# A change to a kernel

A Trainium2 kernel in Tile for eight cores. Each change is traced through the code before it is run; then its result is given, and at the end why.

## The inputs

From the reference program:

~~~python
D_MODEL = 1024
BATCH = 1
SEQ = 1024
DEPTH = 1
PLE_DIM = 256
D_MIX = D_MODEL
GDN_HEADS = 4
GDN_DK = 128
GDN_DV = 128
GDN_QK_W = GDN_HEADS * GDN_DK
GDN_V_W = GDN_HEADS * GDN_DV
GDN_CONV = 4
GDN_CHUNK = 64
CONF_CH = D_MIX - GDN_V_W
CONF_WIDTH = 31
N_GROUPS = 8
EXPERTS_PER_GROUP = 8
N_EXPERTS = N_GROUPS * EXPERTS_PER_GROUP
TOP_K = 2
D_EXPERT = 256
MOE_BLOCK = 128
EPS = 1e-6
IN_COLS = 2 * GDN_QK_W + 2 * GDN_V_W + 2 * GDN_HEADS + 2 * CONF_CH
kernel_name = 'hybrid_gdn_conformer_hmoe_block'
_drawn_inputs = setup_float32
def setup_float32(seed: int = 0) -> dict:
    key = jax.random.key(0)
    ks = jax.random.split(key, 24)
    f32 = jnp.float32
    def nrm(k, shape, scale):
        return jax.random.normal(k, shape, f32) * scale
    def gain(k, shape):
        return 1.0 + 0.05 * jax.random.normal(k, shape, f32)
    dt = jnp.exp(jax.random.uniform(ks[5], (DEPTH, GDN_HEADS), f32, np.log(1e-3), np.log(1e-1)))
    return {
        'x': nrm(ks[0], (BATCH, SEQ, D_MODEL), 1.0),
        'p': nrm(ks[1], (DEPTH, BATCH, SEQ, PLE_DIM), 1.0),
        'g_mix': gain(ks[2], (DEPTH, D_MODEL)),
        'w_in': nrm(ks[3], (DEPTH, D_MODEL, IN_COLS), D_MODEL ** -0.5),
        'w_conv_qkv': nrm(ks[4], (DEPTH, GDN_CONV, 2 * GDN_QK_W + GDN_V_W), GDN_CONV ** -0.5),
        'a_log': jnp.log(jax.random.uniform(ks[6], (DEPTH, GDN_HEADS), f32, 1.0, 16.0)),
        'dt_bias': dt + jnp.log(-jnp.expm1(-dt)),
        'g_gdn_out': gain(ks[7], (DEPTH, GDN_DV)),
        'b_glu': nrm(ks[8], (DEPTH, 2 * CONF_CH), 0.02),
        'w_conv_dw': nrm(ks[9], (DEPTH, CONF_WIDTH, CONF_CH), CONF_WIDTH ** -0.5),
        'b_conv_dw': nrm(ks[10], (DEPTH, CONF_CH), 0.02),
        'ln_conv_g': gain(ks[11], (DEPTH, CONF_CH)),
        'ln_conv_b': nrm(ks[12], (DEPTH, CONF_CH), 0.02),
        'w_out': nrm(ks[13], (DEPTH, D_MIX, D_MODEL), D_MIX ** -0.5),
        'g_moe': gain(ks[14], (DEPTH, D_MODEL)),
        'w_group_router': nrm(ks[15], (DEPTH, D_MODEL, N_GROUPS), D_MODEL ** -0.5),
        'w_expert_router': nrm(ks[16], (DEPTH, D_MODEL, N_EXPERTS), D_MODEL ** -0.5),
        'w_up': nrm(ks[17], (DEPTH, N_EXPERTS, D_MODEL, 2 * D_EXPERT), D_MODEL ** -0.5),
        'w_down': nrm(ks[18], (DEPTH, N_EXPERTS, D_EXPERT, D_MODEL), D_EXPERT ** -0.5),
        'g_ple': gain(ks[19], (DEPTH, D_MODEL)),
        'w_ple_gate': nrm(ks[20], (DEPTH, D_MODEL, D_MODEL), D_MODEL ** -0.5),
        'w_ple_proj': nrm(ks[21], (DEPTH, PLE_DIM, D_MODEL), PLE_DIM ** -0.5),
        'g_final': gain(ks[22], (D_MODEL,)),
    }
def setup_float32(seed=0):
    import zlib
    import numpy as np
    out = dict(_drawn_inputs(seed))
    spreads = {}
    factors = {'b_glu': 3.714, 'ln_conv_b': 4.496, 'g_ple': 6.908}
    for name, (base, spread) in spreads.items():
        noise = np.random.default_rng([zlib.crc32(name.encode()), seed]).standard_normal(out[name].shape)
        drawn = base * np.exp(spread * noise) if base else spread * noise
        out[name] = __import__('jax').numpy.asarray(drawn.astype(out[name].dtype))
    for name, factor in factors.items():
        out[name] = (out[name] * factor).astype(out[name].dtype)
    return out
def setup_inputs():
    return {k: jnp.asarray(v).astype(jnp.bfloat16) for k, v in setup_float32(0).items()}
~~~

## The kernel

This version passes the check below. Parts that the changes do not touch are left out, as marked.

~~~python
import math
import concourse.bass as bass
from concourse import mybir
from concourse.masks import make_identity
from concourse.libnrt import PhysicalAddress, get_dma_mask_from_physical, logical_to_physical_core_id
A = mybir.AluOpType
F = mybir.ActivationFunctionType
X = mybir.AxisListType
f32 = mybir.dt.float32
bf = mybir.dt.bfloat16
u32 = mybir.dt.uint32
ALL = [list(range(8))]
EPS = 1e-6
CAP = 16
def input_shard_spec():
    h4 = ("core_a", "core_b")
    return {
        "w_conv_dw": (None, None, h4),
        "b_conv_dw": (None, h4),
    }
def kernel(tc, ins, outs):
    nc = tc.nc
    out = outs[0]
    V, S, G, T = nc.vector, nc.scalar, nc.gpsimd, nc.tensor
# ... lines 25 to 34 left out
    with P0c as P0, PSc as PS:
        def ps(tag="ps"):
            return PS.tile([128, 512], f32, name=tag, tag=tag, bufs=5 if tag == "ps" else 3)
        def psb(tag="ps"):
            return PS.tile([128, 1024], bf, name=tag + "b", tag=tag, bufs=5 if tag == "ps" else 3)
        def a2a(o, i, pat="R P S F -> S P R F", rep=False):
            with tc.collective(replica_groups=ALL, shared_outs=[o], sems=1) as cc:
                (recv,) = cc.sems
                if rep:
                    inc = cc.remote_dma_broadcast_einops(o, i, remote_sem=recv, repeat=pat)
                else:
                    inc = cc.remote_dma_broadcast_einops(o, i, remote_sem=recv, rearrange=pat)
                cc.wait_inc(recv, inc, acquire=[o])
        t = lambda n, s, d=bf: P0.tile(s, d, name=n)
        wpp = t("wpp", [128, 2, 1024])
# ... lines 50 to 53 left out
        po = t("po", [128, 256])
        mixc = t("mixc", [128, 8, 64])
        mixg = t("mixg", [128, 8, 64])
        ident = t("ident", [128, 128])
        vT = t("vT", [128, 24], f32)
# ... lines 59 to 69 left out
        pph = t("pph", [128, 1024])
        P1c = tc.sbuf_pool(name="p1", bufs=1)
        P1 = P1c.__enter__()
        q1 = lambda n, s, d=bf: P1.tile(s, d, name=n)
        f2 = lambda n: P1.tile([128, 512], f32, name=n, tag="f2", bufs=4)
        PEc = tc.sbuf_pool(name="pe", bufs=1, side="right")
        PE_ = PEc.__enter__()
        qe = lambda n, s, d=bf: PE_.tile(s, d, name=n)
        wo = q1("wo", [128, 8, 1024])
        xm = PE_.tile([128, 4, 1024], bf, name="xm", tag="xmdw")
        xh = qe("xh", [32, 1024])
        wi = qe("wi", [128, 6, 8, 128])
# ... lines 82 to 93 left out
        def ldw(b):
            nc.sync.dma_start(out=wi[:, b, :, :], in_=wik[:, :, bass.ds(hd * 128 + cols[b], 128)])
        S.dma_start(out=vA[0:8, :], in_=ins["g_mix"][0].rearrange("(k p) -> k p", p=128))
        for i in range(4):
            nc.sync.dma_start(out=xm[:, i, :], in_=x[bass.ds(j * 512 + 128 * i, 128), :])
        S.dma_start(out=wba[:], in_=wik[:, :, 2048:2056])
        S.dma_start(out=al4[:], in_=ins["a_log"][:, :].broadcast_to([128, 4]))
        S.dma_start(out=dt4[:], in_=ins["dt_bias"][:, :].broadcast_to([128, 4]))
# ... lines 102 to 128 left out
        def ldu(e):
            nc.sync.dma_start(out=wu[:, e], in_=wup[bass.ds(pid * 64 + 8 * e, 8)].rearrange("k p c -> p k c"))
        def sel(o, pat, op, base, cm, fill=0.0):
            G.affine_select(o, o, pattern=pat, compare_op=op, fill=fill, base=base, channel_multiplier=cm)
# ... lines 133 to 143 left out
        onef = q1("onef", [128, 128], f32)
# ... lines 145 to 148 left out
        jcol = q1("jcol", [128, 1], f32)
# ... lines 150 to 153 left out
        pv = psb("pf")
        T.transpose(pv[:, 0:8], vA[0:8, :], ident[0:8, 0:8])
        V.tensor_copy(gA[:, 0:8], pv[:, 0:8])
        n1 = qe("n1", [128, 8, 544])
        jk_ = lambda: P1.tile([128, 1024], bf, name="junk", tag="f2", bufs=4)
        def tr_x(src, P, c0, w):
            pt = psb()
            for k in range(8):
                T.transpose(pt[:, k * 128 : k * 128 + w], src[:, k * 128 : k * 128 + 128], ident[0:P, 0:P])
            V.tensor_tensor(
                n1[:, :, c0 : c0 + w],
                pt[:].rearrange("p (k t) -> p k t", k=8)[:, :, 0:w],
                gA[:, 0:8].unsqueeze(2).broadcast_to([128, 8, w]),
                A.mult,
            )
# ... lines 169 to 173 left out
        pba = ps("pf")
# ... lines 175 to 187 left out
        R = qe("R", [128, 544], f32)
        pR = ps("pf")
        for i in range(4):
            T.matmul(pR[:, 128 * i : 128 * i + 128], lhsT=onef[:], rhs=dR[:, i, :], start=True, stop=True)
        pRh = ps("pf")
        T.matmul(pRh[:, 0:32], lhsT=onef[0:32, :], rhs=dRh[:], start=True, stop=True)
        S.activation(R[:, 32:544], pR[:], F.Copy)
        S.activation(R[:, 0:32], pRh[:, 0:32], F.Copy)
        tri = q1("tri", [128, 128], f32)
        G.memset(tri[:], 1.0)
        t3 = tri[:].rearrange("p (b c) -> p b c", b=2)
        sel(t3, [[64, 2], [1, 64]], A.is_ge, 0, -1)
        sel(t3, [[-64, 2], [0, 64]], A.is_ge, 0, 1)
        kst = q1("kst", [128, 128], f32)
        G.memset(kst[:], 1.0)
        sel(kst[:], [[-1, 128]], A.is_gt, 0, 1)
        neg = q1("neg", [128, 128])
# ... lines 205 to 208 left out
        sbd = q1("sbd", [128, 128], f32)
        G.memset(sbd[:], 1.0)
        s3 = sbd[:].rearrange("p (b c) -> p b c", b=2)
        sel(s3, [[-64, 2], [-1, 64]], A.is_gt, 0, 1)
        sel(s3, [[64, 2], [0, 64]], A.is_ge, 63, -1)
        hsel = q1("hsel", [128, 2, 128], f32)
        G.memset(hsel[:], 0.0)
        G.memset(hsel[0:64, 0, :], 1.0)
        G.memset(hsel[64:128, 1, :], 1.0)
        lm = q1("lm", [128, 6, 128])
        G.memset(lm[:], 0.0)
        for li in range(6):
# ... lines 221 to 242 left out
        eg = sc[:, 24:40]
        sk, br2, sq, ngc = sc[:, 40:44], sc[:, 44:48], sc[:, 48:52], sc[:, 52:56]
        gt_ = f2("gt")
        gt = gt_[:].rearrange("p (i c) -> p i c", i=4)
        Dm = q1("Dm", [128, 512], f32)
        Dm3 = Dm[:].rearrange("p (i c) -> p i c", i=4)
        LT = q1("LT", [128, 4, 128])
# ... lines 250 to 254 left out
        vk = q1("vk", [128, 4, 256])
        kd = q1("kd", [128, 2, 4, 128])
# ... lines 257 to 259 left out
        bcv, ggo, bu, bgh = vB2[:, 0:1], vB2[:, 1:2], vB2[:, 2:3], vB2[:, 3:4]
# ... lines 261 to 263 left out
        fz = lambda n: P1.tile([128, 512], f32, name=n, tag="fz", bufs=3)
        wu = t("wu", [128, 8, 8, 512])
        wd = [None]
        def ldu(e):
            nc.sync.dma_start(out=wu[:, e], in_=wup[bass.ds(pid * 64 + 8 * e, 8)].rearrange("k p c -> p k c"))
        def ldd(e):
            nc.sync.dma_start(out=wd[0][:, e], in_=wdn[bass.ds(pid * 16 + 2 * e, 2)].rearrange("k p c -> p k c"))
        def ldue(es, src):
            for e in es:
                G.tensor_copy(wu[0:1, e, 0, 0:1], src)
            for e in es:
                ldu(e)
# ... lines 276 to 280 left out
        AT = q1("AT", [128, 2, 4, 128])
# ... lines 282 to 287 left out
        zs = q1("zs", [128, 512])
# ... lines 289 to 298 left out
        with tc.manual_schedule(engines={mybir.EngineType.PE, mybir.EngineType.DVE, mybir.EngineType.Activation}):
            class Fill:
                def __init__(self, items):
                    self.items, self.pos = items, 0
                def take(self, n):
                    while self.pos < len(self.items):
                        kind, fn = self.items[self.pos]
                        if kind and n <= 0:
                            return
                        n -= kind
                        fn()
                        self.pos += 1
            def mm8(b, hf, tile):
                c = slice(272 * hf, 272 * hf + 272)
                def one(k):
                    if k == 0:
                        tile[0] = ps("pf" if b else "ps")
                    T.matmul(tile[0][:, 0:272], lhsT=wi[:, b, k, :], rhs=n1[:, k, c], start=(k == 0), stop=(k == 7))
                return [(1, lambda k=k: one(k)) for k in range(8)]
            def rawev(b, hf, tile):
                c = slice(272 * hf, 272 * hf + 272)
                return lambda: V.tensor_tensor(raw[:, b, c], tile[0][:, 0:272], R[:, c], A.mult)
            pcs = {}
            def conv4m(b, i):
                if i == 0:
                    pcs[b] = ps("pf" if b else "ps")
                db = [1, 0, 2][b]
                T.matmul(pcs[b][:], lhsT=dq[:, 3 * i + db, :], rhs=raw[:, b, 29 + i : 29 + i + 512], start=(i == 0), stop=(i == 3))
            ths = {}
            def conv4t(b):
                ths[b] = f2("th")
                S.activation(ths[b][:], pcs[b][:], F.Tanh, scale=0.5)
            def conv4v(b):
                dst = vt[:] if b == 2 else kq[:, b, :]
                V.scalar_tensor_tensor(dst, ths[b][:], 1.0, pcs[b][:], A.add, A.mult)
            pvq = psb("pf")
# ... lines 335 to 358 left out
            for kind, fn in mm8(0, 0, tk[0]):
                fn()
            S.activation(bet, bet, F.Tanh, scale=0.5)
            for i in range(4):
                V.tensor_scalar(gt[:, i, :], tri[:], g[:, i : i + 1], None, A.mult)
            rawev(0, 0, tk[0])()
            tv = [[None], [None]]
            FL1 = Fill(mm8(2, 1, tv[1]) + mm8(2, 0, tv[0]))
            FL1.take(3)
# ... lines 368 to 372 left out
            for i in range(4):
                T.matmul(pD[:, 128 * i : 128 * i + 128], lhsT=kst[:], rhs=gt[:, i, :], start=True, stop=False)
                T.matmul(pD[:, 128 * i : 128 * i + 128], lhsT=ident[:], rhs=neg[:], start=False, stop=True)
            conv4v(0)
            S.activation(Dm[:], pD[:], F.Exp)
            k2 = P1.tile([128, 512], bf, name="k2", tag="kq2")
            V.tensor_tensor(k2[:], kT, kT, A.mult)
# ... lines 380 to 382 left out
            ptk = psb("pf")
            for i in range(4):
                T.transpose(ptk[:, 128 * i : 128 * i + 128], kT[:, 128 * i : 128 * i + 128], ident[:])
            k4 = ptk[:, 0:512].rearrange("p (i c) -> p i c", i=4)
            pk = ps()
            for i in range(4):
                T.matmul(pk[:, i : i + 1], lhsT=k2[:, 128 * i : 128 * i + 128], rhs=ones[:, 0:1], start=True, stop=True)
            pg = ps()
            T.matmul(pg[:, 0:4], lhsT=tri[:], rhs=g, start=True, stop=True)
            T.matmul(pg[:, 4:8], lhsT=sbd[:], rhs=g, start=True, stop=True)
            T.matmul(pg[:, 8:12], lhsT=hsel[:, 0, :], rhs=g, start=True, stop=True)
            T.matmul(pg[:, 12:16], lhsT=hsel[:, 1, :], rhs=g, start=True, stop=True)
            S.activation(eg, pg[:, 0:16], F.Exp)
# ... lines 396 to 400 left out
            for gp in range(2):
# ... lines 402 to 408 left out
                FL1.take(5 if gp else 4)
                pt0[gp] = psb()
                for i in (2 * gp, 2 * gp + 1):
                    T.transpose(pt0[gp][:, 128 * (i % 2) : 128 * (i % 2) + 128], Um[:, i, :], ident[:])
                S.activation(Tm[:, r].rearrange("p i c -> p (i c)"), pt0[gp][:, 0:256], F.Copy)
            for li in range(2, 6):
                G.tensor_tensor(Mb[:, li], LT[:], lm[:, li, :].unsqueeze(1).broadcast_to([128, 4, 128]), A.mult)
            G.tensor_tensor(dg[:], ident[:].unsqueeze(1).broadcast_to([128, 8, 128]), eg[:, 8:16].unsqueeze(2).broadcast_to([128, 8, 128]), A.mult)
            dE = P1.tile([128, 4, 128], bf, name="dE", tag="kq2")
            G.tensor_tensor(dE[:], ident[:].unsqueeze(1).broadcast_to([128, 4, 128]), eg[:, 0:4].unsqueeze(2).broadcast_to([128, 4, 128]), A.mult)
            V.tensor_scalar(ngc, eg[:, 0:4], -1.0, None, A.mult)
            FL1.take(99)
            rawev(2, 1, tv[1])()
            rawev(2, 0, tv[0])()
            tq_ = [[None], [None]]
            q0_ = mm8(1, 0, tq_[0])
            FL2 = Fill(mm8(1, 1, tq_[1]) + q0_[:2] + [(0, rawev(1, 1, tq_[1]))] + q0_[2:])
            def vkk(i):
                S.activation(vk[:, i, 128:256], k4[:, i, :], F.Copy, scale=ngc[:, i : i + 1])
            def vkv(i):
                S.activation(vk[:, i, 0:128], ptv[:, 128 * i : 128 * i + 128], F.Copy, scale=sq[:, i : i + 1])
            def kd1(i):
                S.activation(kd[64:128, 1, i, :], k4[64:128, i, :], F.Copy, scale=eg[64:128, 4 + i : 5 + i])
            for li in range(1, 6):
                pPs, pTs, pXs = {}, {}, {}
                for gp in range(2):
                    r = slice(2 * gp, 2 * gp + 2)
                    pPs[gp] = ps()
                    for ii in range(2):
                        i = 2 * gp + ii
                        T.matmul(pPs[gp][:, 128 * ii : 128 * ii + 128], lhsT=Mb[:, li, i, :], rhs=Tm[:, i, :], start=True, stop=True)
                    S.activation(nP[:, r, :].rearrange("p i c -> p (i c)"), pPs[gp][:, 0:256], F.Copy, scale=-1.0)
                if li in (3, 4, 5):
                    FL2.take(1 if li < 5 else 2)
                if li < 5:
                    for gp in range(2):
                        pTs[gp] = ps()
# ... lines 446 to 460 left out
                if li == 1:
                    conv4m(2, 0)
                    conv4m(2, 1)
                    vkk(0)
                    vkk(1)
                    V.tensor_tensor(kd[0:64, 0], k4[0:64], eg[0:64, 4:8].unsqueeze(2).broadcast_to([64, 4, 128]), A.mult)
                if li == 2:
                    conv4m(2, 2)
                    conv4m(2, 3)
                    vkk(2)
                    conv4t(2)
                    vkk(3)
                    conv4v(2)
                if li == 3:
                    FL2.take(3)
                    kd1(0)
                    kd1(1)
                    pvb = psb("pf")
                    T.transpose(pvb[:, 0:28], vB[0:28, :], ident[0:28, 0:28])
                    T.transpose(pvb[:, 64:96], vC[:], ident[0:32, 0:32])
# ... lines 481 to 485 left out
                if li == 4:
                    ptv = psb("pf")
                    for i in range(4):
                        T.transpose(ptv[:, 128 * i : 128 * i + 128], vt[:, 128 * i : 128 * i + 128], ident[:])
                    FL2.take(2)
                    kd1(2)
                    kd1(3)
                    vkv(0)
                if li == 5:
                    vkv(1)
                    vkv(2)
                    vkv(3)
            dwu = PE_.tile([128, 4096], bf, name="dwu", tag="xmdw")
            dw2 = dwu[:, 0:2048].rearrange("p (b g c) -> p b g c", b=2, g=16)
            u2 = dwu[:, 2048:3136].rearrange("p (b t) -> p b t", b=2)
            for hf in range(2):
# ... lines 502 to 506 left out
                )
            G.memset(u2[64:128, :, 543:544], 0.0)
            tg = {}
            def gev(hf):
                c = slice(272 * hf, 272 * hf + 272)
                tg[hf] = fz("tg")
                V.tensor_tensor(tg[hf][:, 0:272], tgt[hf][0][:, 0:272], R[:, c], A.mult)
                S.activation(tg[hf][:, 0:272], tg[hf][:, 0:272], F.Tanh, scale=0.5, bias=bgh)
            def uev(hf):
                c = slice(272 * hf, 272 * hf + 272)
                tu = fz("tu")
                V.tensor_tensor(tu[:, 0:272], tut[hf][0][:, 0:272], R[:, c], A.mult)
                S.activation(tu[:, 0:272], tu[:, 0:272], F.Identity, bias=bu)
                V.scalar_tensor_tensor(u[:, c], tg[hf][:, 0:272], 1.0, tu[:, 0:272], A.add, A.mult)
            tgt, tut = [[None], [None]], [[None], [None]]
            g1, u1, g0, u0 = mm8(4, 1, tgt[1]), mm8(3, 1, tut[1]), mm8(4, 0, tgt[0]), mm8(3, 0, tut[0])
            FL3 = Fill(
                g1 + u1[:3] + [(0, lambda: gev(1))] + u1[3:] + g0[:3] + [(0, lambda: uev(1))] + g0[3:]
                + u0[:3] + [(0, lambda: gev(0))] + u0[3:]
            )
            def mk_uw(gp):
                for i in (2 * gp, 2 * gp + 1):
                    pU = ps()
                    T.matmul(pU[:, 0:256], lhsT=Um[:, i, :], rhs=vk[:, i, :], start=True, stop=True)
                    if i % 2:
                        S.activation(uw[:, i, :], pU[:, 0:256], F.Copy, scale=br2[:, i : i + 1])
                    else:
                        V.tensor_scalar(uw[:, i, :], pU[:, 0:256], br2[:, i : i + 1], None, A.mult)
            def mk_AT(gp):
                for h in range(2):
                    pA = ps()
                    T.matmul(pA[:, 0:256], lhsT=ident[:], rhs=dg[:, 4 * h + 2 * gp : 4 * h + 2 * gp + 2, :], start=True, stop=False, skip_group_check=True)
                    for m in range(2):
                        i = 2 * gp + m
                        T.matmul(pA[:, 128 * m : 128 * m + 128], lhsT=uw[:, i, 128:256], rhs=kd[:, h, i, :], start=False, stop=(m == 1), skip_group_check=True)
                    dst = AT[:, h, 2 * gp : 2 * gp + 2, :].rearrange("p i c -> p (i c)")
                    if h:
                        V.tensor_copy(dst, pA[:, 0:256])
                    else:
                        S.activation(dst, pA[:, 0:256], F.Copy)
            pcv = ps("pf")
            def taps(lo, hi):
                for g_ in range(lo, hi):
                    for b in range(2):
                        T.matmul(pcv[64 * b : 64 * b + 64, :], lhsT=dw2[:, b, g_, :], rhs=u2[:, b, 2 + 2 * g_ : 514 + 2 * g_], start=(g_ == 0), stop=(g_ == 15), tile_position=(0, 64 * b))
            pks = {}
            def kdm(n):
                i, h = n // 2, n % 2
                pks[n] = ps()
                T.matmul(pks[n][:, 0:128], lhsT=kd[:, h, i, :], rhs=uw[:, i, 0:128], start=True, stop=(n == 0))
            def xfm(n):
                i, h = n // 2, n % 2
                pX1 = ps()
                T.matmul(pX1[:, 0:128], lhsT=AT[:, h, i, :], rhs=Xf[:, n, :], start=True, stop=True)
                S.activation(Xf[:, n + 1, :], pX1[:, 0:128], F.Copy)
            mk_uw(0)
            FL2.take(3)
            mk_uw(1)
            FL2.take(99)
            rawev(1, 0, tq_[0])()
# ... lines 567 to 569 left out
            FL3.take(2)
            mk_AT(1)
            kdm(1)
            for i in range(4):
                conv4m(1, i)
            conv4t(1)
            conv4v(1)
            q2 = P1.tile([128, 512], bf, name="q2", tag="kq2")
            for n in range(1, 8):
# ... lines 579 to 585 left out
                    pE = ps("pf")
                    T.matmul(pE[:], lhsT=ones[:], rhs=dE[:].rearrange("p i c -> p (i c)"), start=True, stop=True)
                    G.tensor_tensor(q2[:], qT, qT, A.mult)
                    pGq = ps("pf")
# ... lines 590 to 594 left out
                    pQ = ps("pf")
# ... lines 596 to 598 left out
                else:
                    FL3.take(3)
# ... lines 601 to 604 left out
            for n in range(8):
                T.matmul(pY[:, 64 * n : 64 * n + 64], lhsT=Xf[:, n, :], rhs=Qe[:, 64 * n : 64 * n + 64], start=True, stop=True)
            S.activation(Yt[:], pY[:], F.Copy)
            FL3.take(99)
            pz = ps("pf")
            for k in range(8):
                T.matmul(pz[:], lhsT=wi[:, 5, k, :], rhs=n1[:, k, 32:544], start=(k == 0), stop=(k == 7))
            zr = fz("zr")
            V.tensor_tensor(zr[:], pz[:], R[:, 32:544], A.mult)
            tz = fz("tz")
            uev(0)
            V.tensor_scalar(u[:, 0:32], u[:, 0:32], jcol[:], None, A.mult)
            S.activation(tz[:], zr[:], F.Tanh, scale=0.5)
            pl_ = S.preload_act_table_set("natural_log_exp_and_others")
# ... lines 619 to 623 left out
            pM = ps()
            T.matmul(pM[:], lhsT=e128[:], rhs=q2[:], start=True, stop=False)
            V.tensor_scalar(Sin[:], Sall[:, bass.ds(vsl, 1), :].rearrange("p a b -> p (a b)"), jcol[:], None, A.mult)
            for b in range(2):
                V.tensor_copy(u2[0:64, b, 2:544], u[64 * b : 64 * b + 64, 2:544])
                V.tensor_copy(u2[64:128, b, 2:543], u[64 * b : 64 * b + 64, 3:544])
            V.scalar_tensor_tensor(zs[:], tz[:], 1.0, zr[:], A.add, A.mult)
            T.matmul(po_[:], lhsT=Sin[:], rhs=Yt[:], start=False, stop=True, skip_group_check=True)
            S.activation(o2[:], po_[:], F.Square)
            V.scalar_tensor_tensor(oz[:], po_[:], ggo, zs[:], A.mult, A.mult)
            taps(0, 4)
            T.matmul(pM[:], lhsT=o128[:], rhs=o2[:], start=False, stop=True)
            taps(4, 16)
# ... lines 637 to 641 left out
            inc1 = cc.remote_dma_broadcast_einops(mixg[:], yg[:], remote_sem=cc.sems[2], rearrange="R P S F -> S P R F")
# ... lines 643 to 649 left out
            pS = ps("pf")
# ... lines 651 to 655 left out
            lt_ = P1.tile([128, 512], f32, name="lt", tag="fz", bufs=3)
# ... lines 657 to 664 left out
            V.tensor_scalar(dl, ident[:], v1, None, A.mult)
            cnb_ = P1.tile([128, 512], f32, name="cnb", tag="fz", bufs=3)
            cnb = cnb_[:].rearrange("p (i c) -> p i c", i=4)
            pS2 = ps("pf")
            T.matmul(pS2[:, 0:128], lhsT=onef[:], rhs=dl, start=True, stop=True)
            cn_ = P1.tile([128, 512], f32, name="cn", tag="fz", bufs=3)
            cn = cn_[:].rearrange("p (i c) -> p i c", i=4)
            V.tensor_tensor(cn, mc.rearrange("p (h c) -> p h c", h=4), mu.unsqueeze(1).broadcast_to([128, 4, 128]), A.subtract)
            for h in range(4):
                V.tensor_scalar(cn[:, h, :], cn[:, h, :], vT[:, 16 + h : 17 + h], None, A.mult)
            V.tensor_tensor(cn, cn, pS2[:, 0:128].unsqueeze(1).broadcast_to([128, 4, 128]), A.mult)
            tl_ = P1.tile([128, 512], f32, name="tl", tag="f2", bufs=4)
# ... lines 677 to 684 left out
        PEc.__exit__(None, None, None)
        PWc = tc.sbuf_pool(name="pw", bufs=1, side="right", reuse_waits="tile")
        PW = PWc.__enter__()
        wd[0] = PW.tile([128, 8, 2, 1024], bf, name="wd")
# ... lines 689 to 692 left out
        pT = q1("pT", [128, 2, 128])
        ptp = psb()
        for k in range(2):
            T.transpose(ptp[:, 128 * k : 128 * k + 128], po[:, 128 * k : 128 * k + 128], ident[:])
        if True:
            V.tensor_copy(pT[:].rearrange("p a b -> p (a b)"), ptp[:, 0:256])
        for n in range(2):
            pz2 = ps()
            for k in range(2):
                T.matmul(pz2[:], lhsT=pT[:, k, :], rhs=wpp[:, k, 512 * n : 512 * n + 512], start=(k == 0), stop=(k == 1))
            if True:
                S.activation(pph[:, 512 * n : 512 * n + 512], pz2[:], F.Copy, scale=0.5)
        phs = [ps("pf"), ps("pf")]
# ... lines 706 to 714 left out
        with tc.sbuf_pool(name="p2", bufs=1, reuse_waits="tile") as P2:
            q2_ = lambda n, s, d=bf: P2.tile(s, d, name=n)
            st = q2_("st", [128, 24], f32)
            jk = q2_("jk", [128, 512])
            hb = P2.tile([128, 1024], bf, name="hb", tag="hb")
            hT = P2.tile([128, 8, 128], bf, name="hT", tag="hT")
            def tr_h(src, dst, gv):
                for hf in range(2):
                    pt = psb()
                    for kk in range(4):
                        k = 4 * hf + kk
                        T.transpose(pt[:, 128 * kk : 128 * kk + 128], src[:, 128 * k : 128 * k + 128], ident[:])
                    if hf:
                        V.tensor_tensor(dst[:, 4:8, :], pt[:, 0:512].rearrange("p (k t) -> p k t", k=4), gv[:, 4:8].unsqueeze(2).broadcast_to([128, 4, 128]), A.mult)
                    else:
                        for k in range(4):
                            S.activation(dst[:, k, :], pt[:, 128 * k : 128 * k + 128], F.Copy, scale=gv[:, k : k + 1])
            rst_ = st[:, 2:3]
            xr = P2.tile([128, 1024], bf, name="xr", tag="xrof")
# ... lines 734 to 743 left out
            O = q2_("O", [128, 4, 8, 2, 16])
            def build_O(q):
                src = ps_[:].rearrange("p (c i) -> p c i", c=8)[:, :, 2 * q : 2 * q + 2]
                for ii in range(2):
                    r = V.tensor_tensor(O[:, q, :, ii, :], src[:, :, ii].unsqueeze(2).broadcast_to([128, 8, 16]), iob[:].unsqueeze(1).broadcast_to([128, 8, 16]), A.is_equal)
                return r
# ... lines 750 to 764 left out
            pwm = ps()
            for _ in range(8):
                T.matmul(pwm[:], lhsT=hb[:, 0:128], rhs=hb[:, 0:512], start=True, stop=True)
            S.activation(xr[:], hs[:], F.Copy, scale=rst_)
            G.tensor_tensor(xr[:], xr[:], gmr[:], A.mult)
# ... lines 770 to 789 left out
            with tc.collective(replica_groups=ALL, shared_outs=[r[:] for r in Xr], sems=4) as cc:
                incs = []
                for q in range(4):
                    Xs = P2.tile([128, 8, 8, 32], bf, name="Xs%d" % q, tag="xs", bufs=4)
# ... lines 794 to 816 left out
            pc2 = [ps("pf"), ps("pf")]
            Yps, Yrs, acts = {}, {}, {}
            def up(e):
                xq, io = Xr[e // 2], (e % 2) * 16
                pu = ps()
                for m in (0, 1, 2, 3):
                    for k in range(8):
                        T.matmul(pu[:, 128 * m : 128 * m + 128], lhsT=wu[:, e, k, 128 * m : 128 * m + 128], rhs=xq[:, :, k, io : io + 16], start=(k == 0), stop=(k == 7))
                ta = P2.tile([128, 256], f32, name="ta", tag="ta", bufs=2)
                S.activation(ta[:], pu[:, 0:256], F.Tanh, scale=0.5)
                V.scalar_tensor_tensor(ta[:], ta[:], 1.0, pu[:, 0:256], A.add, A.mult)
                act = P2.tile([128, 2, 128], bf, name="act", tag="act", bufs=2)
                V.tensor_tensor(act[:].rearrange("p a b -> p (a b)"), ta[:], pu[:, 256:512], A.mult)
                acts[e] = act
            def down(e):
                pc, ee = divmod(e, 2)
                if ee == 0:
                    Yps[pc] = P2.tile([128, 2, 1024], bf, name="Yp", tag="xs", bufs=4)
                    Yrs[pc] = P2.tile([128, 2, 1024], bf, name="Yr", tag="yr", bufs=3)
# ... lines 836 to 855 left out
            def comb(pc):
                for n in range(2):
                    for ee in range(2):
                        e = 2 * pc + ee
                        T.matmul(pc2[n][:], lhsT=Gm[:, e, :], rhs=Yrs[pc][:, ee, 512 * n : 512 * n + 512], start=(e == 0), stop=(e == 7))
            def overflow():
                nmax = nc.values_load(cmi[0:1, 0:1], min_val=0, max_val=256)
                with tc.If(nmax > CAP):
                    wuF = [P2.tile([128, 4, 512], bf, name="wuF%d" % a, tag="xs", bufs=4) for a in range(2)]
                    wdF = P2.tile([128, 2, 1024], bf, name="wdF", tag="xs", bufs=4)
                    wx = P2.tile([128, 2048], bf, name="wx", tag="xs", bufs=4)
                    xT = wx[:, 0:1024].rearrange("p (k t) -> p k t", k=8)
                    aF = wx[:, 1024:1280].rearrange("p (k t) -> p k t", k=2)
                    tF = P2.tile([128, 256], f32, name="tF", tag="ta", bufs=2)
                    fo = P2.tile([128, 256], f32, name="fo", tag="ta", bufs=2)
# ... lines 871 to 913 left out
            def gates():
                pct = ps("pf")
# ... lines 916 to 933 left out
                OG = P2.tile([128, 8, 8, 16], bf, name="OG", tag="hb2")
# ... lines 935 to 945 left out
            pwm2 = ps("pf")
# ... lines 947 to 963 left out
            hb2 = P2.tile([128, 1024], bf, name="hb2", tag="hb2")
            hT2 = P2.tile([128, 8, 128], bf, name="hT2", tag="hT")
# ... lines 966 to 975 left out
            pwm3 = ps("pf")
# ... lines 977 to 982 left out
            tq = P2.tile([128, 1024], bf, name="tq", tag="hb")
# ... lines 984 to 996 left out
            of = P2.tile([128, 1024], bf, name="of", tag="xrof")
            oa = [P2.tile([128, 8, 256], bf, name="oa%d" % n, tag="xs", bufs=4) for n in range(4)]
# ... lines 999 to 1023 left out
~~~

## The check

Each version is built for the chip and then run in the instruction-level simulator with its race detector on. The run must end, and the outputs must be finite and agree with the reference within bounds. A version can fail by a data race, a semaphore race, a deadlock, NaN or inf, wrong values, a read of memory that it has not written, or a refusal by the build. The simulator fills memory that was never written with NaN and refuses most reads of bytes that still belong to an earlier tile. Tile gives a tile its slot at its first write; tiles of one tag take their slots in the order in which the code first writes them, while other ready work may be reordered; a deadlock over slots is found when the kernel is built. The race detector takes semaphore waits and drains, with what follows from them, as order. Queue order serves between TensorE's matmuls and transposes, except in the row-tile case below; on another engine it does not order a compute instruction's write after an earlier compute instruction's read, whatever the distance. It also counts as data races, when nothing orders them, two engines on one PSUM bank and 32-partition quadrant, reads included; two matmuls from different row tiles of one tiling mode into one bank and quadrant; and two Pool instructions in which different Q7 cores both read or both write the same 16 partitions, the cores being counted from each operand's start partition. A wait on an engine's compute instruction covers its earlier compute instructions. Most reads of SBUF or PSUM bytes last written under another tensor's name are refused, padding included.

## Change 1, to the kernel above

~~~diff
--- before.py
+++ after.py
@@ -193,12 +193,12 @@
         T.matmul(pRh[:, 0:32], lhsT=onef[0:32, :], rhs=dRh[:], start=True, stop=True)
         S.activation(R[:, 32:544], pR[:], F.Copy)
         S.activation(R[:, 0:32], pRh[:, 0:32], F.Copy)
-        tri = q1("tri", [128, 128], f32)
+        tri = q1("tri", [128, 128])
         G.memset(tri[:], 1.0)
         t3 = tri[:].rearrange("p (b c) -> p b c", b=2)
         sel(t3, [[64, 2], [1, 64]], A.is_ge, 0, -1)
         sel(t3, [[-64, 2], [0, 64]], A.is_ge, 0, 1)
-        kst = q1("kst", [128, 128], f32)
+        kst = q1("kst", [128, 128])
         G.memset(kst[:], 1.0)
         sel(kst[:], [[-1, 128]], A.is_gt, 0, 1)
         neg = q1("neg", [128, 128])
@@ -206,12 +206,12 @@
         n3 = neg[:].rearrange("p (b c) -> p b c", b=2)
         sel(n3, [[64, 2], [1, 64]], A.is_ge, 0, -1, fill=-30000.0)
         sel(n3, [[-64, 2], [0, 64]], A.is_ge, 0, 1, fill=-30000.0)
-        sbd = q1("sbd", [128, 128], f32)
+        sbd = q1("sbd", [128, 128])
         G.memset(sbd[:], 1.0)
         s3 = sbd[:].rearrange("p (b c) -> p b c", b=2)
         sel(s3, [[-64, 2], [-1, 64]], A.is_gt, 0, 1)
         sel(s3, [[64, 2], [0, 64]], A.is_ge, 63, -1)
-        hsel = q1("hsel", [128, 2, 128], f32)
+        hsel = q1("hsel", [128, 2, 128])
         G.memset(hsel[:], 0.0)
         G.memset(hsel[0:64, 0, :], 1.0)
         G.memset(hsel[64:128, 1, :], 1.0)
@@ -242,8 +242,9 @@
         bet, y, ay, g = sc[:, 0:4], sc[:, 4:8], sc[:, 8:12], sc[:, 12:16]
         eg = sc[:, 24:40]
         sk, br2, sq, ngc = sc[:, 40:44], sc[:, 44:48], sc[:, 48:52], sc[:, 52:56]
-        gt_ = f2("gt")
-        gt = gt_[:].rearrange("p (i c) -> p i c", i=4)
+        gt = P1.tile([128, 2, 4, 128], bf, name="gt", tag="f2", bufs=4)
+        gb = q1("gb", [128, 2, 4])
+        gl = q1("gl", [128, 4], f32)
         Dm = q1("Dm", [128, 512], f32)
         Dm3 = Dm[:].rearrange("p (i c) -> p i c", i=4)
         LT = q1("LT", [128, 4, 128])
@@ -359,22 +360,77 @@
             for kind, fn in mm8(0, 0, tk[0]):
                 fn()
             S.activation(bet, bet, F.Tanh, scale=0.5)
+            V.tensor_copy(gb[:, 0], g)
+            V.tensor_tensor(gl[:], g, gb[:, 0], A.subtract)
+            V.tensor_copy(gb[:, 1], gl[:])
+            rawev(0, 0, tk[0])()
             for i in range(4):
-                V.tensor_scalar(gt[:, i, :], tri[:], g[:, i : i + 1], None, A.mult)
-            rawev(0, 0, tk[0])()
-            tv = [[None], [None]]
-            FL1 = Fill(mm8(2, 1, tv[1]) + mm8(2, 0, tv[0]))
-            FL1.take(3)
+                V.tensor_scalar(gt[:, 0, i, :], tri[:], g[:, i : i + 1], None, A.mult)
+                V.tensor_scalar(gt[:, 1, i, :], tri[:], gl[:, i : i + 1], None, A.mult)
+            tv, tq_, tz_ = [[None], [None]], [[None], [None]], [None]
+            tgt, tut = [[None], [None]], [[None], [None]]
+            pg = ps()
+            for a in range(2):
+                for x_, mk in enumerate((tri[:], sbd[:], hsel[:, 0, :], hsel[:, 1, :])):
+                    T.matmul(pg[:, 4 * x_ : 4 * x_ + 4], lhsT=mk, rhs=gb[:, a], start=(a == 0 and x_ == 0), stop=(a == 1 and x_ == 3), skip_group_check=True)
+            S.activation(eg, pg[:, 0:16], F.Exp)
+            def z_one(k):
+                if k == 0:
+                    tz_[0] = ps("pf")
+                T.matmul(tz_[0][:], lhsT=wi[:, 5, k, :], rhs=n1[:, k, 32:544], start=(k == 0), stop=(k == 7))
+            tg = {}
+            def zev():
+                zr = fz("zr")
+                V.tensor_tensor(zr[:], tz_[0][:], R[:, 32:544], A.mult)
+                tz = fz("tz")
+                S.activation(tz[:], zr[:], F.Tanh, scale=0.5)
+                V.scalar_tensor_tensor(zs[:], tz[:], 1.0, zr[:], A.add, A.mult)
+            def gev(hf):
+                c = slice(272 * hf, 272 * hf + 272)
+                tg[hf] = fz("tg")
+                V.tensor_tensor(tg[hf][:, 0:272], tgt[hf][0][:, 0:272], R[:, c], A.mult)
+                S.activation(tg[hf][:, 0:272], tg[hf][:, 0:272], F.Tanh, scale=0.5, bias=bgh)
+            def uev(hf):
+                c = slice(272 * hf, 272 * hf + 272)
+                tu = fz("tu")
+                V.tensor_tensor(tu[:, 0:272], tut[hf][0][:, 0:272], R[:, c], A.mult)
+                S.activation(tu[:, 0:272], tu[:, 0:272], F.Identity, bias=bu)
+                V.scalar_tensor_tensor(u[:, c], tg[hf][:, 0:272], 1.0, tu[:, 0:272], A.add, A.mult)
+            grp = [
+                (mm8(2, 1, tv[1]), rawev(2, 1, tv[1])),
+                (mm8(2, 0, tv[0]), rawev(2, 0, tv[0])),
+                (mm8(1, 1, tq_[1]), rawev(1, 1, tq_[1])),
+                (mm8(1, 0, tq_[0]), rawev(1, 0, tq_[0])),
+                ([(1, lambda k=k: z_one(k)) for k in range(8)], zev),
+                (mm8(4, 1, tgt[1]), lambda: gev(1)),
+                (mm8(3, 1, tut[1]), lambda: uev(1)),
+                (mm8(4, 0, tgt[0]), lambda: gev(0)),
+                (mm8(3, 0, tut[0]), None),
+            ]
+            items, ev = [], None
+            for mms, fn in grp:
+                items += mms[:2] + ([(0, ev)] if ev else []) + mms[2:]
+                ev = fn
+            FL = Fill(items)
+            FL.take(2)
             for i in range(4):
                 conv4m(0, i)
             conv4t(0)
             V.tensor_scalar(bet, bet, 0.5, 0.5, A.mult, A.add)
             pD = ps()
             for i in range(4):
-                T.matmul(pD[:, 128 * i : 128 * i + 128], lhsT=kst[:], rhs=gt[:, i, :], start=True, stop=False)
+                T.matmul(pD[:, 128 * i : 128 * i + 128], lhsT=kst[:], rhs=gt[:, 0, i, :], start=True, stop=False)
+                T.matmul(pD[:, 128 * i : 128 * i + 128], lhsT=kst[:], rhs=gt[:, 1, i, :], start=False, stop=False)
                 T.matmul(pD[:, 128 * i : 128 * i + 128], lhsT=ident[:], rhs=neg[:], start=False, stop=True)
+            FL.take(3)
             conv4v(0)
             S.activation(Dm[:], pD[:], F.Exp)
+            def vkk(i):
+                S.activation(vk[:, i, 128:256], k4[:, i, :], F.Copy, scale=ngc[:, i : i + 1])
+            def vkv(i):
+                S.activation(vk[:, i, 0:128], ptv[:, 128 * i : 128 * i + 128], F.Copy, scale=sq[:, i : i + 1])
+            def kd1(i):
+                S.activation(kd[64:128, 1, i, :], k4[64:128, i, :], F.Copy, scale=eg[64:128, 4 + i : 5 + i])
             k2 = P1.tile([128, 512], bf, name="k2", tag="kq2")
             V.tensor_tensor(k2[:], kT, kT, A.mult)
             pG = ps()
@@ -384,15 +440,14 @@
             for i in range(4):
                 T.transpose(ptk[:, 128 * i : 128 * i + 128], kT[:, 128 * i : 128 * i + 128], ident[:])
             k4 = ptk[:, 0:512].rearrange("p (i c) -> p i c", i=4)
+            V.tensor_scalar(ngc, eg[:, 0:4], -1.0, None, A.mult)
+            for i in range(4):
+                vkk(i)
+            kd1(0)
+            kd1(1)
             pk = ps()
             for i in range(4):
                 T.matmul(pk[:, i : i + 1], lhsT=k2[:, 128 * i : 128 * i + 128], rhs=ones[:, 0:1], start=True, stop=True)
-            pg = ps()
-            T.matmul(pg[:, 0:4], lhsT=tri[:], rhs=g, start=True, stop=True)
-            T.matmul(pg[:, 4:8], lhsT=sbd[:], rhs=g, start=True, stop=True)
-            T.matmul(pg[:, 8:12], lhsT=hsel[:, 0, :], rhs=g, start=True, stop=True)
-            T.matmul(pg[:, 12:16], lhsT=hsel[:, 1, :], rhs=g, start=True, stop=True)
-            S.activation(eg, pg[:, 0:16], F.Exp)
             V.tensor_scalar(sk, pk[:, 0:4], 4 * EPS, None, A.add)
             V.reciprocal(br2, sk)
             V.tensor_tensor(br2, br2, bet, A.mult)
@@ -406,29 +461,20 @@
                 V.tensor_tensor(Mb[:, 0, r], LT[:, r], lmb(0), A.mult)
                 V.tensor_tensor(Um[:, r], ident[:].unsqueeze(1).broadcast_to([128, 2, 128]), Mb[:, 0, r], A.subtract)
                 V.tensor_tensor(Mb[:, 1, r], LT[:, r], lmb(1), A.mult)
-                FL1.take(5 if gp else 4)
+                FL.take(5 if gp else 9)
                 pt0[gp] = psb()
                 for i in (2 * gp, 2 * gp + 1):
                     T.transpose(pt0[gp][:, 128 * (i % 2) : 128 * (i % 2) + 128], Um[:, i, :], ident[:])
                 S.activation(Tm[:, r].rearrange("p i c -> p (i c)"), pt0[gp][:, 0:256], F.Copy)
+                kd1(2 + gp)
             for li in range(2, 6):
                 G.tensor_tensor(Mb[:, li], LT[:], lm[:, li, :].unsqueeze(1).broadcast_to([128, 4, 128]), A.mult)
             G.tensor_tensor(dg[:], ident[:].unsqueeze(1).broadcast_to([128, 8, 128]), eg[:, 8:16].unsqueeze(2).broadcast_to([128, 8, 128]), A.mult)
             dE = P1.tile([128, 4, 128], bf, name="dE", tag="kq2")
             G.tensor_tensor(dE[:], ident[:].unsqueeze(1).broadcast_to([128, 4, 128]), eg[:, 0:4].unsqueeze(2).broadcast_to([128, 4, 128]), A.mult)
-            V.tensor_scalar(ngc, eg[:, 0:4], -1.0, None, A.mult)
-            FL1.take(99)
-            rawev(2, 1, tv[1])()
-            rawev(2, 0, tv[0])()
-            tq_ = [[None], [None]]
-            q0_ = mm8(1, 0, tq_[0])
-            FL2 = Fill(mm8(1, 1, tq_[1]) + q0_[:2] + [(0, rawev(1, 1, tq_[1]))] + q0_[2:])
-            def vkk(i):
-                S.activation(vk[:, i, 128:256], k4[:, i, :], F.Copy, scale=ngc[:, i : i + 1])
-            def vkv(i):
-                S.activation(vk[:, i, 0:128], ptv[:, 128 * i : 128 * i + 128], F.Copy, scale=sq[:, i : i + 1])
-            def kd1(i):
-                S.activation(kd[64:128, 1, i, :], k4[64:128, i, :], F.Copy, scale=eg[64:128, 4 + i : 5 + i])
+            V.tensor_tensor(kd[0:64, 0], k4[0:64], eg[0:64, 4:8].unsqueeze(2).broadcast_to([64, 4, 128]), A.mult)
+            FA = [0, 0, 1, 1, 1, 2]
+            FB = [0, 0, 0, 3, 3, 3]
             for li in range(1, 6):
                 pPs, pTs, pXs = {}, {}, {}
                 for gp in range(2):
@@ -438,8 +484,7 @@
                         i = 2 * gp + ii
                         T.matmul(pPs[gp][:, 128 * ii : 128 * ii + 128], lhsT=Mb[:, li, i, :], rhs=Tm[:, i, :], start=True, stop=True)
                     S.activation(nP[:, r, :].rearrange("p i c -> p (i c)"), pPs[gp][:, 0:256], F.Copy, scale=-1.0)
-                if li in (3, 4, 5):
-                    FL2.take(1 if li < 5 else 2)
+                FL.take(FA[li])
                 if li < 5:
                     for gp in range(2):
                         pTs[gp] = ps()
@@ -461,20 +506,13 @@
                 if li == 1:
                     conv4m(2, 0)
                     conv4m(2, 1)
-                    vkk(0)
-                    vkk(1)
-                    V.tensor_tensor(kd[0:64, 0], k4[0:64], eg[0:64, 4:8].unsqueeze(2).broadcast_to([64, 4, 128]), A.mult)
                 if li == 2:
                     conv4m(2, 2)
                     conv4m(2, 3)
-                    vkk(2)
                     conv4t(2)
-                    vkk(3)
                     conv4v(2)
                 if li == 3:
-                    FL2.take(3)
-                    kd1(0)
-                    kd1(1)
+                    FL.take(FB[li])
                     pvb = psb("pf")
                     T.transpose(pvb[:, 0:28], vB[0:28, :], ident[0:28, 0:28])
                     T.transpose(pvb[:, 64:96], vC[:], ident[0:32, 0:32])
@@ -487,11 +525,10 @@
                     ptv = psb("pf")
                     for i in range(4):
                         T.transpose(ptv[:, 128 * i : 128 * i + 128], vt[:, 128 * i : 128 * i + 128], ident[:])
-                    FL2.take(2)
-                    kd1(2)
-                    kd1(3)
+                    FL.take(FB[li])
                     vkv(0)
                 if li == 5:
+                    FL.take(FB[li])
                     vkv(1)
                     vkv(2)
                     vkv(3)
@@ -506,24 +543,6 @@
                     A.mult,
                 )
             G.memset(u2[64:128, :, 543:544], 0.0)
-            tg = {}
-            def gev(hf):
-                c = slice(272 * hf, 272 * hf + 272)
-                tg[hf] = fz("tg")
-                V.tensor_tensor(tg[hf][:, 0:272], tgt[hf][0][:, 0:272], R[:, c], A.mult)
-                S.activation(tg[hf][:, 0:272], tg[hf][:, 0:272], F.Tanh, scale=0.5, bias=bgh)
-            def uev(hf):
-                c = slice(272 * hf, 272 * hf + 272)
-                tu = fz("tu")
-                V.tensor_tensor(tu[:, 0:272], tut[hf][0][:, 0:272], R[:, c], A.mult)
-                S.activation(tu[:, 0:272], tu[:, 0:272], F.Identity, bias=bu)
-                V.scalar_tensor_tensor(u[:, c], tg[hf][:, 0:272], 1.0, tu[:, 0:272], A.add, A.mult)
-            tgt, tut = [[None], [None]], [[None], [None]]
-            g1, u1, g0, u0 = mm8(4, 1, tgt[1]), mm8(3, 1, tut[1]), mm8(4, 0, tgt[0]), mm8(3, 0, tut[0])
-            FL3 = Fill(
-                g1 + u1[:3] + [(0, lambda: gev(1))] + u1[3:] + g0[:3] + [(0, lambda: uev(1))] + g0[3:]
-                + u0[:3] + [(0, lambda: gev(0))] + u0[3:]
-            )
             def mk_uw(gp):
                 for i in (2 * gp, 2 * gp + 1):
                     pU = ps()
@@ -560,18 +579,16 @@
                 T.matmul(pX1[:, 0:128], lhsT=AT[:, h, i, :], rhs=Xf[:, n, :], start=True, stop=True)
                 S.activation(Xf[:, n + 1, :], pX1[:, 0:128], F.Copy)
             mk_uw(0)
-            FL2.take(3)
             mk_uw(1)
-            FL2.take(99)
-            rawev(1, 0, tq_[0])()
+            for i in range(4):
+                conv4m(1, i)
             kdm(0)
             S.activation(Xp[:, 1, :], pks[0][:, 0:128], F.Copy)
             mk_AT(0)
-            FL3.take(2)
+            FL.take(3)
             mk_AT(1)
             kdm(1)
-            for i in range(4):
-                conv4m(1, i)
+            FL.take(2)
             conv4t(1)
             conv4v(1)
             q2 = P1.tile([128, 512], bf, name="q2", tag="kq2")
@@ -597,7 +614,7 @@
                         T.matmul(pQ[:, 128 * i : 128 * i + 128], lhsT=uw[:, i, 128:256], rhs=qkT[:, i, :], start=True, stop=True)
                     V.tensor_tensor(Qe[:], Qd[:], pQ[:], A.add)
                 else:
-                    FL3.take(3)
+                    FL.take(3)
             inc0 = cc.remote_dma_broadcast_einops(Sall[:], Xp[:, 8, :], remote_sem=cc.sems[0], repeat="R P F -> S P R F")
             cc.wait_inc(cc.sems[0], inc0, acquire=[Sall[:]])
             ldue([2], Sall[0:1, 0, 0:1])
@@ -605,17 +622,6 @@
             for n in range(8):
                 T.matmul(pY[:, 64 * n : 64 * n + 64], lhsT=Xf[:, n, :], rhs=Qe[:, 64 * n : 64 * n + 64], start=True, stop=True)
             S.activation(Yt[:], pY[:], F.Copy)
-            FL3.take(99)
-            pz = ps("pf")
-            for k in range(8):
-                T.matmul(pz[:], lhsT=wi[:, 5, k, :], rhs=n1[:, k, 32:544], start=(k == 0), stop=(k == 7))
-            zr = fz("zr")
-            V.tensor_tensor(zr[:], pz[:], R[:, 32:544], A.mult)
-            tz = fz("tz")
-            uev(0)
-            V.tensor_scalar(u[:, 0:32], u[:, 0:32], jcol[:], None, A.mult)
-            S.activation(tz[:], zr[:], F.Tanh, scale=0.5)
-            pl_ = S.preload_act_table_set("natural_log_exp_and_others")
             po_ = ps()
             for i in range(4):
                 T.matmul(po_[:, 128 * i : 128 * i + 128], lhsT=uw[:, i, 0:128], rhs=qkT[:, i, :], start=(i == 0), stop=False, skip_group_check=True)
@@ -623,22 +629,26 @@
                 T.matmul(po_[:, 64 * n : 64 * n + 64], lhsT=Xp[:, n, :], rhs=Qe[:, 64 * n : 64 * n + 64], start=False, stop=False, skip_group_check=True)
             pM = ps()
             T.matmul(pM[:], lhsT=e128[:], rhs=q2[:], start=True, stop=False)
+            pl_ = S.preload_act_table_set("natural_log_exp_and_others")
+            FL.take(12)
             V.tensor_scalar(Sin[:], Sall[:, bass.ds(vsl, 1), :].rearrange("p a b -> p (a b)"), jcol[:], None, A.mult)
-            for b in range(2):
-                V.tensor_copy(u2[0:64, b, 2:544], u[64 * b : 64 * b + 64, 2:544])
-                V.tensor_copy(u2[64:128, b, 2:543], u[64 * b : 64 * b + 64, 3:544])
-            V.scalar_tensor_tensor(zs[:], tz[:], 1.0, zr[:], A.add, A.mult)
             T.matmul(po_[:], lhsT=Sin[:], rhs=Yt[:], start=False, stop=True, skip_group_check=True)
             S.activation(o2[:], po_[:], F.Square)
             V.scalar_tensor_tensor(oz[:], po_[:], ggo, zs[:], A.mult, A.mult)
-            taps(0, 4)
+            FL.take(5)
             T.matmul(pM[:], lhsT=o128[:], rhs=o2[:], start=False, stop=True)
-            taps(4, 16)
+            FL.take(99)
             fr = f2("fr")
             S.activation(fr[:], pM[:], F.Ln, bias=eps2c[:])
             S.activation(frb[:], fr[:], F.Exp, scale=-0.5)
             yg = q1("yg", [128, 8, 64])
             V.tensor_tensor(yg[:].rearrange("p a b -> p (a b)"), oz[:], frb[:], A.mult)
+            uev(0)
+            V.tensor_scalar(u[:, 0:32], u[:, 0:32], jcol[:], None, A.mult)
+            for b in range(2):
+                V.tensor_copy(u2[0:64, b, 2:544], u[64 * b : 64 * b + 64, 2:544])
+                V.tensor_copy(u2[64:128, b, 2:543], u[64 * b : 64 * b + 64, 3:544])
+            taps(0, 16)
             inc1 = cc.remote_dma_broadcast_einops(mixg[:], yg[:], remote_sem=cc.sems[2], rearrange="R P S F -> S P R F")
             S.activation(cT[:].rearrange("p a b -> p (a b)"), pcv[:], F.Identity, bias=bcv, scale=0.5)
             inc2 = cc.remote_dma_broadcast_einops(mixc[:], cT[:], remote_sem=cc.sems[1], rearrange="R P S F -> S P R F")
@@ -662,17 +672,16 @@
             V.tensor_scalar(v1, v1, 0.0, EPS, A.max, A.add)
             G.tensor_tensor(v1, v1, mhalf[:, 0:1], A.pow)
             dl = lt_[:, 256:384]
-            V.tensor_scalar(dl, ident[:], v1, None, A.mult)
             cnb_ = P1.tile([128, 512], f32, name="cnb", tag="fz", bufs=3)
             cnb = cnb_[:].rearrange("p (i c) -> p i c", i=4)
-            pS2 = ps("pf")
-            T.matmul(pS2[:, 0:128], lhsT=onef[:], rhs=dl, start=True, stop=True)
             cn_ = P1.tile([128, 512], f32, name="cn", tag="fz", bufs=3)
             cn = cn_[:].rearrange("p (i c) -> p i c", i=4)
             V.tensor_tensor(cn, mc.rearrange("p (h c) -> p h c", h=4), mu.unsqueeze(1).broadcast_to([128, 4, 128]), A.subtract)
+            V.tensor_scalar(dl, ident[:], v1, None, A.mult)
+            pS2 = ps("pf")
+            T.matmul(pS2[:, 0:128], lhsT=onef[:], rhs=dl, start=True, stop=True)
             for h in range(4):
-                V.tensor_scalar(cn[:, h, :], cn[:, h, :], vT[:, 16 + h : 17 + h], None, A.mult)
-            V.tensor_tensor(cn, cn, pS2[:, 0:128].unsqueeze(1).broadcast_to([128, 4, 128]), A.mult)
+                V.scalar_tensor_tensor(cn[:, h, :], cn[:, h, :], vT[:, 16 + h : 17 + h], pS2[:, 0:128], A.mult, A.mult)
             tl_ = P1.tile([128, 512], f32, name="tl", tag="f2", bufs=4)
             tl = tl_[:].rearrange("p (i c) -> p i c", i=4)
             yc = q1("yc", [128, 4, 128])
@@ -690,18 +699,6 @@
         G.tensor_copy(wu[0:1, 3:5, 0, 0:1], mixg[0:1, 0:2, 0:1])
         for l, e in ((ldd, 0), (ldd, 1), (ldd, 2), (ldu, 3), (ldd, 3), (ldu, 4)):
             l(e)
-        pT = q1("pT", [128, 2, 128])
-        ptp = psb()
-        for k in range(2):
-            T.transpose(ptp[:, 128 * k : 128 * k + 128], po[:, 128 * k : 128 * k + 128], ident[:])
-        if True:
-            V.tensor_copy(pT[:].rearrange("p a b -> p (a b)"), ptp[:, 0:256])
-        for n in range(2):
-            pz2 = ps()
-            for k in range(2):
-                T.matmul(pz2[:], lhsT=pT[:, k, :], rhs=wpp[:, k, 512 * n : 512 * n + 512], start=(k == 0), stop=(k == 1))
-            if True:
-                S.activation(pph[:, 512 * n : 512 * n + 512], pz2[:], F.Copy, scale=0.5)
         phs = [ps("pf"), ps("pf")]
         for n in range(2):
             T.matmul(phs[n][:], lhsT=ident[:], rhs=xo[:, 512 * n : 512 * n + 512], start=True, stop=False)
@@ -762,10 +759,21 @@
             pl = ps()
             for k in range(8):
                 T.matmul(pl[:, 0:72], lhsT=hT[:, k, :], rhs=wr[:, k, :], start=(k == 0), stop=(k == 7))
+            pT = q2_("pT", [128, 2, 128])
+            ptp = psb("pf")
+            for k in range(2):
+                T.transpose(ptp[:, 128 * k : 128 * k + 128], po[:, 128 * k : 128 * k + 128], ident[:])
+            S.activation(pT[:].rearrange("p a b -> p (a b)"), ptp[:, 0:256], F.Copy)
             pwm = ps()
-            for _ in range(8):
+            for _ in range(4):
                 T.matmul(pwm[:], lhsT=hb[:, 0:128], rhs=hb[:, 0:512], start=True, stop=True)
+            pz2 = [ps("pf"), ps("pf")]
+            for n in range(2):
+                for k in range(2):
+                    T.matmul(pz2[n][:], lhsT=pT[:, k, :], rhs=wpp[:, k, 512 * n : 512 * n + 512], start=(k == 0), stop=(k == 1))
             S.activation(xr[:], hs[:], F.Copy, scale=rst_)
+            for n in range(2):
+                S.activation(pph[:, 512 * n : 512 * n + 512], pz2[n][:], F.Copy, scale=0.5)
             G.tensor_tensor(xr[:], xr[:], gmr[:], A.mult)
             pp2 = ps()
             with tc.high_priority():
~~~

### Trace

Step 1. Inventory of the hunks.
- tri, kst, sbd, hsel go from f32 to bf16 (pool P1).
- gt becomes bf16 [128,2,4,128] in tag f2; gb and gl are new.
- FL1, FL2 and FL3 become one list FL; pg moves earlier; gev/uev move earlier; z joins the list through z_one/zev.
- pD takes a second matmul with gt[:,1].
- vkk, kd1, ngc move up before pk; the kd half-write moves before the li loop.
- FA/FB drive the fills in the li loop.
- The q convolution `conv4m(1, i)` moves to right after `mk_uw(1)`.
- u, u2 and taps move behind yg; one preload moves.
- cn uses one scalar_tensor_tensor per h, with pS2 in PSUM.
- The code of pT, ptp, pz2 moves into the P2 block; pwm runs 4 times instead of 8.

Step 2. Are the masks and gt legal? gt holds 2*4*128*2 = 2048 bytes per partition, the same as the f32 [128,512] of tag f2. The masks hold 0 and 1, which bf16 represents exactly. g is split as `gb[:, 0]` plus the rest `gl`, so both factors of each matmul are bf16. gb[:,0], gl and gb[:,1] are written in that order before gt and pg read them. Closed.

Step 3. Is pg's accumulation right with one start? The first matmul (a=0, x_=0) clears the has_written bits of the bank. Columns 4:8, 8:12 and 12:16 then find clear bits and overwrite, and a=1 adds to all four. The Trainium skill's PSUM page gives this idiom for groups on disjoint columns. No other group starts in that bank while pg lives. In pD each 128-column group runs start, middle, stop before the next start; a later start clears bits only of finished columns, and leaves data. Closed.

Step 4. In cn, is the new operand legal? in0 is SBUF, the scalar is vT[:,16+h], in1 is pS2 in PSUM: one PSUM tensor input, and the output goes in place over in0 with the same shape [128,128]. Legal.

Step 5. The FL order. Each group is built as `items += mms[:2] + ([(0, ev)] if ev else []) + mms[2:]`, so the evacuation of group k stands after the second matmul of group k+1. Group numbers: 0 tv[1], 1 tv[0], 2 tq_[1], 3 tq_[0], 4 z, each 8 matmuls. `take(n)` issues exactly n matmuls and also any zero-cost item that follows at once.
- rawev(2,1) stands after matmul 10.
- rawev(2,0) stands after matmul 18.
- rawev(1,1) stands after matmul 26.
- rawev(1,0) stands after matmul 34.

Step 6. The takes, run by hand. `FL.take(2)` gives 2; `FL.take(3)` gives 5. In the gp loop, `FL.take(5 if gp else 9)` gives 14 then 19, so rawev(2,1) and rawev(2,0) have both run before the li loop. conv4m(2,0) at li=1 therefore finds raw[:,2] whole. Closed for v.
li loop: FA = 0,1,1,1,2 for li 1 to 5, FB = 3,3,3 for li 3 to 5.
- li=1: 19. li=2: 20. li=3: 21, then 24.
- li=4: 25, then 28; rawev(1,1) runs after 26.
- li=5: 30, then 33.
At 33 the last matmul issued is z[0]; the next item is z[1], of cost 1, so take returns. rawev(1,0) has not run. FL is a name of this change, so no unchanged left-out line can take from it.

Step 7. Does anything run rawev(1,0) before the q convolution? After the loop stand `mk_uw(0)`, `mk_uw(1)`, then `for i in range(4): conv4m(1, i)`. The removed lines there were `FL2.take(99)` and `rawev(1, 0, tq_[0])()`, and no replacement stands between. The next take is `FL.take(3)` after `mk_AT(0)`: z[1] is matmul 34, and only then does rawev(1,0) write raw[:,1,0:272].
conv4m(1,0) reads `raw[:, 1, 29:541]`; conv4m(1,3) reads 32:544. Columns 29 to 271 of b=1 are written only by rawev(1,0), so far as the printed lines show. The definition of raw is left out, but its halves 0:272 and 272:544 are each filled by a rawev.

Step 8. Could dependency tracking mend the order? The block is under manual_schedule for PE, DVE and Activation, and dependencies follow the traced accesses: a read traced before the write becomes a write-after-read edge, so rawev(1,0) waits for the convolution, not the reverse. The convolution thus reads 243 columns per partition of bytes not yet written, on every schedule. The result goes through pcs[1], conv4t(1), conv4v(1) into the q half of kq, hence q2 and onward to the output.

Step 9. Do the pf slots (3) deadlock in the build first? At li=4, tq_[1], tq_[0] and ptv are live, provided pvb's readers (left out) have been issued; rawev(1,1) then frees one. At li=5, tq_[0], ptv and z are live; vkv(3) is the last read of ptv. Then pcs[1] takes its slot beside tq_[0] and z: three. rawev(1,0) waits on the convolution's read, which needs no slot of its own, so no cycle up to that point. In the n loop pE, pGq and pQ take pf slots too; the readers of pE and pGq and the branch conditions are left out, so that stretch stays open.

Step 10. The rest, briefly. fz (3): zr, tz, tg in order, with zr and tz released at zs; closed. u2's copies follow `uev(0)` and the mask on u[:,0:32], before taps; closed. pT is written by Activation before the pz2 matmuls read it, and pph is written after them; its later readers are left out or later.

Step 11. Weighing. The one certain fault is the count 33 against 34: the q convolution reads the first half of raw[:,1] before any instruction has written it. It holds on every schedule. The open pf stretch is only possible, and ranks below. The forecast is a read of never-written memory, which shows as the simulator's NaN fill if it is not named as such.

Verdict before the run: it reads memory that it has not written, or goes out of bounds (chance of passing: 4 in 100).

### Result

The version read memory that it had not written, or went out of bounds.

~~~text
concourse.bass_interp.WorkerFailure: Worker process crashed during simulation: 1 (exit code 1), 2 (exit code 1), 3 (exit code 1), 4 (exit code 1), 5 (exit code 1), 6 (exit code 1), 7 (exit code 1), 8 (exit code 1)
Worker 1 raised RuntimeError: Attempt to read data for sbuf tensor raw_370 (id: 61) accessed memory that's partially uninitialized
(The other workers' errors are in this exception's `raised`, and on stderr.)
~~~

## Trying a fix

Steps 6 and 7 found this: `raw_370` is `raw`, partially uninitialized when `conv4m(1, i)` reads it at count 33. A repair must run `rawev(1, 0)` before the convolution; moving one matmul from the later take reaches matmul 34, and with it `rawev(1, 0)`, and keeps every later total.

~~~diff
--- before.py
+++ after.py
@@ -581,4 +581,5 @@
             mk_uw(0)
             mk_uw(1)
+            FL.take(1)
             for i in range(4):
                 conv4m(1, i)
@@ -586,5 +587,5 @@
             S.activation(Xp[:, 1, :], pks[0][:, 0:128], F.Copy)
             mk_AT(0)
-            FL.take(3)
+            FL.take(2)
             mk_AT(1)
             kdm(1)
~~~

`FL.take(1)` issues `z_one(1)`, matmul 34, then the zero-cost `rawev(1, 0)`, so both halves of `raw[:, 1]` precede the convolution. The total after `mk_AT(0)` stays 36, so later pf and fz allocations keep the order with which the build already passed; `tq_[0]` is only released sooner. What remains is a fault hidden behind the stopped run, in the moved z, gate or output stretches, or in wrong values. That weighs less than the exact count. Chance of passing: 86 in 100.

The patched version passed the check.

The run confirms that nothing in the patched version fails the check; it was not run on a chip. The patch cures the fault: the evacuation now precedes the reads. It gives up one filler matmul between `mk_AT(0)` and `mk_AT(1)`, where the take falls from 3 to 2. Raising the last entry of `FA` from 2 to 3 would also reach matmul 34 before the convolution; it was not run, and it shifts the later totals by one unless a later take is lowered. No run tested the change's other hunks alone.

## Why change 1 failed

What decides is the order in the code. The block is manually scheduled and the convolution's read is traced before `rawev(1, 0)` writes, so no dependency makes the read wait for it. The rule comes from the printed code and the message. Before the change, `FL2.take(99)` and `rawev(1, 0, tq_[0])()` stood ahead of the convolution. On a chip the matmul would take whatever bytes lay there (not run), so the result would be harmed.

The trace in hindsight. The forecast was right, by the real cause; steps 6 and 7 decided it.

Step 1 is false in "vkk, kd1, ngc move up before pk": of the `kd1` calls only `kd1(0)` and `kd1(1)` do; `kd1(2 + gp)` runs in the gp loop. Step 5 is false in "issues exactly n matmuls" for `FL.take(99)`: the list holds 72, so it takes what remains.

Step 9 left the pf slots of the n loop open because of left-out lines. The failing version was already being simulated when it stopped, so its build had found no slot deadlock, and the patched version passed with the same later takes. The 243 columns of step 8 recount correctly.

To carry over. When separate filler lists are merged and a drain such as `take(99)` is replaced by counted takes, add the takes up to each consumer and compare the sum with the position of the zero-cost item that writes its input.
